# A change to a kernel

A Trainium2 kernel in raw Bass. Each change is traced through the code before it is run; then its result is given, and at the end why.

## The inputs

From the reference program:

~~~python
D_MODEL = 2048
BATCH = 1
SEQ = 256
DEPTH = 1
CHUNK = 64
HEAD_DIM = 128
SWA_Q_HEADS = 8
SWA_KV_HEADS = 2
WINDOW = 128
WINDOW_CHUNKS = WINDOW // CHUNK
SB_HEADS = 8
SB_BLOCK = 128
DN_HEADS = 8
DN_CONV = 4
SWA_Q_W = SWA_Q_HEADS * HEAD_DIM
SWA_KV_W = SWA_KV_HEADS * HEAD_DIM
SB_W = SB_HEADS * HEAD_DIM
DN_W = DN_HEADS * HEAD_DIM
IN_WIDTHS = (SWA_Q_W, SWA_KV_W, SWA_KV_W,
             SB_W, SB_W, SB_W,
             3 * DN_W, DN_HEADS, DN_HEADS, DN_W,
             D_MODEL, D_MODEL, D_MODEL)
N_IN = sum(IN_WIDTHS)
N_GROUPS = 4
EXPERTS_PER_GROUP = 8
N_EXPERTS = N_GROUPS * EXPERTS_PER_GROUP
TOP_K = 2
D_EXPERT = 512
MOE_BLOCK = 128
PLE_DIM = 256
kernel_name = "hybrid_swa_stickbreak_gdn_hiermoe"
~~~

The reference program's inputs, by name, type and shape:

~~~text
x: float32 [1, 256, 2048]
p: float32 [1, 1, 256, 256]
mix_norm: float32 [1, 2048]
w_in: float32 [1, 2048, 14864]
swa_q_norm: float32 [1, 128]
swa_k_norm: float32 [1, 128]
swa_sinks: float32 [1, 8]
sb_q_norm: float32 [1, 128]
sb_k_norm: float32 [1, 128]
dn_conv: float32 [1, 4, 3072]
dn_a_log: float32 [1, 8]
dn_dt_bias: float32 [1, 8]
dn_out_norm: float32 [1, 128]
w_branch_a: float32 [1, 1024, 2048]
w_branch_b: float32 [1, 1024, 2048]
w_branch_c: float32 [1, 1024, 2048]
w_out: float32 [1, 2048, 2048]
ffn_norm: float32 [1, 2048]
w_group: float32 [1, 2048, 4]
b_group: float32 [1, 4]
w_router: float32 [1, 2048, 32]
b_router: float32 [1, 32]
w_e_gate: float32 [1, 32, 2048, 512]
w_e_up: float32 [1, 32, 2048, 512]
w_e_down: float32 [1, 32, 512, 2048]
ple_norm: float32 [1, 2048]
w_ple_gate: float32 [1, 2048, 2048]
w_ple_proj: float32 [1, 256, 2048]
~~~

## The kernel

This version passes the check below. Parts that the changes do not touch are left out, as marked.

~~~python
import concourse.bass as bass
from concourse import mybir
from contextlib import ExitStack
F32 = mybir.dt.float32
F32R = mybir.dt.float32r
I32 = mybir.dt.int32
ALU = mybir.AluOpType
ACT = mybir.ActivationFunctionType
AX = mybir.AxisListType
ds = bass.ds
P = 128
D = 2048
KT = D // P
S = 256
TT = S // P
CH = 64
NCH = S // CH
NH = 8
# ... lines 19 to 23 left out
NE, NG, EPG = 32, 4, 8
# ... lines 25 to 30 left out
BIG = 1e30
F_NGC, F_BETA, F_BEG, F_KD, F_SINK, F_EGL, F_CONV = 0, 2, 4, 6, 8, 9, 13
# ... lines 33 to 35 left out
PAIRS, PRO = 4, 4
NG_U, NU, POOL_UNITS = 72, 88, 8
def gate_units(i):
    return range(4) if i == 0 else range(6 * i - 2, 6 * i + 2)
def branch_units(i):
    return range(6 * i + 8, 6 * i + 10) if i < 11 else range(70, 72)
# ... lines 42 to 47 stand in the diff
    ctx = ExitStack()
    with ctx:
        def sb(name, shape, dt=F32):
            return ctx.enter_context(nc.sbuf_tensor(name, shape, dt))
# ... lines 52 to 71 stand in the diff
                sems[name] = ctx.enter_context(nc.semaphore(name))
            return sems[name]
        def event(name, n):
            name, before = base.get(name, (name, 0))
            return sem(name), n + before
        ring_at = -(-nc.sbuf_base // 32) * 32
        ring = sb("ring", [P, 24576])
        x_tok_at = -(-nc.sbuf_base // 32) * 32
        x_tok = sb("x_tok", [P, TT, D])
        xnT_at = -(-nc.sbuf_base // 32) * 32
        xnT = sb("xnT", [P, KT, S])
        mo_at = -(-nc.sbuf_base // 32) * 32
        mo = sb("mo", [P, 10240])
        hp_at = -(-nc.sbuf_base // 32) * 32
        hp = sb("hp", [P, 4096])
# ... lines 87 to 99 left out
        sq_sb, r_sb, qk_sb, sq_dn, r_dn, qk_dn, vt_sw, pttt = (tmp(512) for _ in range(8))
        za, sp, am, smx, pT = (tmp(384) for _ in range(5))
        sq_sw, r_sw, q_sw, ez, pm, v_sw, decT, eG = (tmp(256) for _ in range(8))
        attnT, kbg, vb, kdec, nwT, vn, raw_z, raw_sw, raw_v, v_sb = (tmp(256) for _ in range(10))
        state = tmp(P)
        abw, abT = r_dn[:, 0:S], r_dn[:, S:2 * S]
        abw = abw.rearrange("p (t n) -> p t n", t=KT)
        v_sb = v_sb.rearrange("p (t n) -> p t n", t=TT)
        vt_sw = vt_sw.rearrange("p (g n) -> p g n", g=2)
        raw_sb = sb("raw_sb", [P, 2, S])
        raw_dn = sb("raw_dn", [P, 3, 3 + S])
        kT_sw = sb("kT_sw", [P, 2, S])
        hs = sb("hs", [P, F_CONV])
# ... lines 113 to 115 left out
        gt = q_sw[:, 0:128].rearrange("p (i n) -> p i n", i=8)
        rows = sb("rows", [1, 64])
        rb = sb("rb", [P, 64])
        gains = sb("gains", [P, 8])
        ng, ngf, ngp = sb("ng", [P, KT]), sb("ngf", [P, KT]), sb("ngp", [P, KT])
# ... lines 121 to 128 stand in the diff
        wr = sb("wr", [P, KT, NG + NE])
        lg = sb("lg", [P, TT, NG + NE])
# ... lines 131 to 137 left out
        jobs = sb("jobs", [1, 3, NE], I32)
# ... lines 139 to 142 left out
        swT = tail[:, 768:1024].rearrange("p (t s) -> p t s", t=TT)
        hh, hT, eg = tail[:, 1024:1152], tail[:, 1152:1280], tail[:, 1280:1408]
        ysb = raw_dn[:, :, :].rearrange("p a b -> p (a b)")[:, 0:512]
# ... lines 146 to 153 stand in the diff
        xl = nc.alloc_sbuf_tensor_at("xl", [P, KT, S], F32R, offset=xnT_at)
        wh = [nc.alloc_sbuf_tensor_at(f"wh{p}", [P, KT, P], F32R, offset=ring_at + 8192 * (PAIRS + p)) for p in range(PAIRS)]
        wl = [nc.alloc_sbuf_tensor_at(f"wl{p}", [P, KT, P], F32R, offset=ring_at + 8192 * p) for p in range(PAIRS)]
        h_hi = nc.alloc_sbuf_tensor_at("h_hi", [P, TT, KT, P], F32R, offset=xnT_at)
# ... lines 158 to 166 stand in the diff
        ol = nc.alloc_sbuf_tensor_at("ol", [P, 3, NH, S], F32R, offset=mo_at + 4 * 4096)
        mh = nc.alloc_sbuf_tensor_at("mh", [P, KT, S], F32R, offset=mo_at)
        ml = nc.alloc_sbuf_tensor_at("ml", [P, KT, S], F32R, offset=hp_at)
        esig = [ring[:, 22528 + 512 * t:23040 + 512 * t] for t in range(TT)]
        macc = [ring[:, 23552 + 512 * t:24064 + 512 * t] for t in range(TT)]
# ... lines 172 to 182 stand in the diff
        w_br_v = [w.rearrange("a (t p) n -> p (a t) n", p=P) for w in (w_branch_a, w_branch_b, w_branch_c)]
        w_out_v = w_out.rearrange("a (t p) n -> p (a t) n", p=P)
# ... lines 185 to 187 left out
        wpg_v = w_ple_gate.rearrange("a (t p) n -> p (a t) n", p=P)
        wpp_v = w_ple_proj.rearrange("a (t p) n -> p (a t) n", p=P)
        out_v = out.rearrange("a (t p) n -> p (a t) n", p=P)
# ... lines 191 to 195 left out
        def _(sp):
            sp.dma_start(x_tok[:], x.rearrange("a (t p) n -> p (a t) n", p=P)).then_inc(sem("x_in"), 16)
            sp.dma_start(ng[:], mix_norm.rearrange("a (t p) -> p (a t)", p=P)).then_inc(sem("ng_in"), 16)
# ... lines 199 to 226 left out
            def unit_load(u):
                if u < PAIRS:
                    sp.wait_ge(*event("tile_mm", 8 * NH + u + 1))
                else:
                    sp.wait_ge(*event("unit_mm", u - PAIRS + 1))
# ... lines 232 to 242 left out
                            of = w_br_v[b][:, k:k + 4, 512 * n:512 * n + 512]
                sp.dma_start(unit_slot[u % PAIRS], of).then_inc(sem(f"ufull{u % PAIRS}"), 16)
# ... lines 245 to 250 stand in the diff
                if i < 2:
                    return sp.dma_start(m_flat[i], weg_v[:, ds(e, 1), i * 4096:i * 4096 + 4096])
# ... lines 253 to 255 left out
            for i in (4, 5, 0, 2, 1, 3):
                if i == 4:
                    sp.wait_ge(*event("mT_lo", 8))
                elif i < 4:
# ... lines 260 to 284 stand in the diff
            pool.iota(ioi, pattern=[[1, NSLOT + WIN]], base=0, channel_multiplier=0)
            pool.memset(ident[:], 0.0)
# ... lines 287 to 293 stand in the diff
            sel_(out=ident[:], in_=ident[:], compare_op=ALU.not_equal, fill=1.0, base=0, pattern=[[-1, P]],
                 channel_multiplier=1).then_inc(sem("ident"), 1)
            sel_(out=negL[:], in_=nones[:], compare_op=ALU.is_ge, fill=0.0, base=0, pattern=[[-1, P]], channel_multiplier=1)
            sel_(out=upper[:], in_=ones[:], compare_op=ALU.is_gt, fill=0.0, base=0, pattern=[[1, P]], channel_multiplier=-1)
# ... lines 298 to 307 stand in the diff
            pool.memset(cumc[0:CH, CH:P], 0.0)
            pool.drain()
            pool.memset(sufc[CH:P, 0:CH], 0.0)
            pool.memset(masksw[CH:P, 1, CH:P], -BIG)
            pool.drain()
            pool.memset(masksw[0:CH, 0, CH:P], -BIG)
            pool.memset(masksw[0:CH, 2, CH:P], -BIG)
            pool.drain()
# ... lines 316 to 319 left out
            pool.drain().then_inc(sem("consts"), 1)
            def lo(p, t):
                pool.wait_ge(*event("w_hi", t + 1))
                pool.tensor_tensor(wl[p][:], slot[p], wh[p][:], ALU.subtract).then_inc(sem("w_lo"), 1)
# ... lines 324 to 328 left out
                                   xh[:, k:k + 4, t * P:t * P + P], ALU.subtract).then_inc(sem("x_lo"), 1)
# ... lines 330 to 332 left out
            pool.drain()
            pool.tensor_tensor(abl[:], abw, abh[:], ALU.subtract).then_inc(sem("ab_parts"), 1)
# ... lines 335 to 344 left out
                    .then_inc(sem("u_lo_pool"), 1)
            for t in range(TT):
# ... lines 347 to 364 stand in the diff
            pe.wait_ge(*event("ident", 1))
            def transposes(src, ready, evac, base):
                for i in range(8):
                    t, k = i // 4, 4 * (i % 4)
                    if i % 4 == 0:
                        pe.wait_ge(*event(ready, base // 4 + t + 1))
                    if i >= 4:
                        pe.wait_ge(*event(evac, base + i - 3))
                    for j in range(4):
                        m = pe.transpose(bank[2 + i % 4][:, j * P:j * P + P], src(t, k + j), ident[:])
                    m.then_inc(sem(evac + "_in"), 1)
            transposes(lambda t, k: x_n[:, t, k * P:k * P + P], "x_n", "xnT", 0)
            def tile(to, p, t, part=0, parts=1):
# ... lines 378 to 381 left out
                for i in range(part * n, part * n + n):
                    w_, x_, k = steps[i]
# ... lines 384 to 392 left out
            mm(bank[6][:, 0:60], ones[0:1, :], rows[0:1, 0:60], start=True, stop=True).then_inc(sem("rows_bc"), 1)
# ... lines 394 to 397 left out
            m.then_inc(sem("abT"), 1)
            pe.wait_ge(*event("abT_sb", 1))
# ... lines 400 to 402 left out
            m.then_inc(sem("ab_tok"), 1)
            for g in range(2):
                tile(bank[1][:, g * S:g * S + S], 2 + g, 2 + g).then_inc(sem("tile_mm"), 1)
            pe.wait_ge(*event("ksw_sq", 1))
            mm(bank[2][:], ones[:], sq_sb, start=True, stop=True).then_inc(sem("ksw_ss"), 1)
            pe.wait_ge(*event("v_raw", 1))
            for i in range(2 * TT):
# ... lines 410 to 417 stand in the diff
                    pe.wait_ge(*event("diag_bc", i - 1))
                mm(bank[4 + i % 2][:], ones[:], (cv if i % 2 == 0 else ex)[:, 0:512], start=True, stop=True)\
# ... lines 420 to 427 left out
            def mix(m, n, dense):
# ... lines 429 to 431 left out
                mm(bank[2][:], ones[:], sq_sb, start=True, stop=True).then_inc(sem("sb_ss"), 1)
# ... lines 433 to 550 left out
            def unit(u, to, hi, lo, k0, first, last, part=0, parts=1):
# ... lines 552 to 556 left out
                for j in range(part * n, part * n + n):
                    x_, w_, t, k = steps[j]
# ... lines 559 to 617 left out
            pe.wait_ge(*event("hT", 8))
            for t in range(TT):
                for k in range(KT):
# ... lines 621 to 626 stand in the diff
            mm(bank[7][:, 32:64], upper[:], O[:, 1, :], start=False, stop=False, skip_group_check=True)
            mm(bank[7][:, 32:64], ones[:], O[:, 0, :], start=False, stop=False, skip_group_check=True)
            mm(bank[6][0:NE, 128:256], O[:, 0, :], ones[:], start=True, stop=False)
            mm(bank[6][0:NE, 128:256], O[:, 1, :], ones[:], start=False, stop=True).then_inc(sem("counts"), 1)
# ... lines 631 to 636 left out
            mm(bank[2][:, 64:96], nwb, ident[0:NE, 0:NE], start=True, stop=True).then_inc(sem("slots"), 1)
# ... lines 638 to 646 left out
            def combine(v, t):
                if t == 0:
                    pe.wait_ge(*event("y", v))
                pe.wait_ge(*event("x2", 2 * v - 1 + t))
                for j in range(4):
                    m = mm(bank[4 + j][:], swT[32 * j:32 * j + 32, t, :], ysb[32 * j:32 * j + 32, :], start=True, stop=True)
                return m
# ... lines 654 to 667 left out
                        combine(v, i // 2).then_inc(sem("c_mm"), 1)
# ... lines 669 to 691 left out
            def expert(e, e1):
                more = pe.value_load(jobs[0:1, 0, ds(e, 1)], min_val=0, max_val=7)
                w0 = pe.value_load(jobs[0:1, 1, ds(e, 1)], min_val=0, max_val=64)
                with pe.If(more > 0):
# ... lines 696 to 744 stand in the diff
        def _(act):
            def f(out, in_, func, **kw):
                return act.activation(out, in_, func, **kw)
# ... lines 748 to 750 left out
            def inverse_root(to, of, scale):
                f(to, of, ACT.Ln, scale=scale, bias=epsb[:, 0:1])
                act.drain()
                return f(to, to, ACT.Exp, scale=-0.5)
            load_exp_ln()
            def mean_squares(ready):
                for t in range(TT):
                    f(dump, x_tok[:, t, :], ACT.Square, accum_out=rs2[:, t:t + 1])
                    act.drain()
                inverse_root(rs2[:, 4:6], rs2[:, 0:2], 1.0 / D).then_inc(sem(ready), 1)
# ... lines 761 to 763 left out
            def hi(h, s):
                p, before = s % PAIRS, 0 if isinstance(h, int) and h < 0 else 1 + 2 * h + s // PAIRS
                act.wait_ge(*event(f"full{p}", 16 * (before + 1)))
                f(wh[p][:], slot[p], ACT.Copy).then_inc(sem("w_hi"), 1)
# ... lines 768 to 772 left out
                f(xh[:, k:k + 4, t * P:t * P + P], xnT[:, k:k + 4, t * P:t * P + P], ACT.Copy).then_inc(sem("x_hi"), 1)
# ... lines 774 to 776 left out
            f(abT[0:16, :], bank[7][0:16, 0:S], ACT.Copy).then_inc(sem("abT_sb"), 1)
            act.wait_ge(*event("tile_mm", 2))
            f(sq_sb, bank[0][:], ACT.Square).then_inc(sem("ksw_sq"), 1)
            hi(0, 0)
            act.wait_ge(*event("ksw_ss", 1))
            inverse_root(r_sb, bank[2][:], 1.0 / P).then_inc(sem("ksw_rt"), 1)
            hi(0, 1)
            act.wait_ge(*event("tile_mm", 4))
            f(sq_dn, bank[1][:], ACT.Copy).then_inc(sem("v_raw"), 1)
            act.wait_ge(*event("vT", 1))
            f(vt_sw, bank[3][:].rearrange("p (g n) -> p g n", g=2), ACT.Copy).then_inc(sem("vt_sw"), 1)
# ... lines 788 to 794 left out
            f(gt[:, 1, :], gt[:, 1, :], ACT.Ln, bias=1.0).then_inc(sem("ab_sp"), 1)
# ... lines 796 to 798 left out
                .then_inc(sem("gc_exp"), 1)
# ... lines 800 to 805 left out
                .then_inc(sem("egl"), 1)
# ... lines 807 to 811 left out
            def mix(n, evac, hi, sigmoid_conv):
# ... lines 813 to 841 left out
                for t in range(TT):
                    f(kbg[:, t * P:t * P + P], bank[6][:, t * P:t * P + P], ACT.Copy, scale=hs[:, F_BEG + t:F_BEG + t + 1])
                    f(vb[:, t * P:t * P + P], bank[6][:, S + t * P:S + t * P + P], ACT.Copy,
                      scale=hs[:, F_BETA + t:F_BETA + t + 1])
                    i = f(kdec[:, t * P:t * P + P], bank[6][:, t * P:t * P + P], ACT.Copy,
                          scale=hs[:, F_KD + t:F_KD + t + 1])
# ... lines 848 to 920 left out
            def x1_squares(n):
                for t in range(TT):
                    act.wait_ge(*event("x1", 2 * n + t + 1))
                    f(dump[:, n * 512:n * 512 + 512], x_tok[:, t, n * 512:n * 512 + 512], ACT.Square,
                      accum_out=sm[:, 4 * t + n:4 * t + n + 1])
# ... lines 926 to 945 left out
            inverse_root(rs2[:, 4:6], rs2[:, 0:2], 1.0 / D).then_inc(sem("x1_rms"), 1)
# ... lines 947 to 953 left out
            act.drain().then_inc(sem("gexps"), 1)
            for k in range(1, KT, 2):
                act.wait_ge(*event("gather_mm", k + 1))
                act.wait_ge(*event("gathered", k))
                f(xs[:, k, 0:NSLOT], bank[2 + k % 4][:], ACT.Copy, scale=ngf[:, k:k + 1]).then_inc(sem("gathered"), 1)
            def window(v):
                act.wait_ge(*event("gate_mm", v))
                f(eg, bank[0][:, 0:P], ACT.Sigmoid).then_inc(sem("gate_sig"), 1)
                act.wait_ge(*event("swT_mm", v))
                f(swT, bank[2][:, 0:S].rearrange("p (t n) -> p t n", t=TT), ACT.Copy).then_inc(sem("swT"), 1)
                act.wait_ge(*event("hT_mm", v))
                f(hT, bank[2][:, S:S + P], ACT.Copy).then_inc(sem("hidT"), 1)
                act.wait_ge(*event("y_mm", v))
                f(ysb, bank[3][:], ACT.Copy).then_inc(sem("y"), 1)
            act.wait_ge(*event("jobs", 1))
            with act.Fori(0, NE) as e:
                more = act.value_load(jobs[0:1, 0, ds(e, 1)], min_val=0, max_val=7)
                w0 = act.value_load(jobs[0:1, 1, ds(e, 1)], min_val=0, max_val=64)
# ... lines 972 to 997 stand in the diff
            def nxt():
                dve.drain()
# ... lines 1000 to 1002 left out
            def evac_T(to, evac, g):
                for i in range(8):
                    t, k = i // 4, 4 * (i % 4)
                    dve.wait_ge(*event(evac + "_in", i + 1))
                    tt(to[:, k:k + 4, t * P:t * P + P], bank[2 + i % 4][:].rearrange("p (k n) -> p k n", k=4),
                       bc(g[:, k:k + 4].unsqueeze(2), [P, 4, P]), ALU.mult).then_inc(sem(evac), 1)
            dve.wait_ge(*event("x_rms", 1))
            for t in range(TT):
                ts(x_n[:, t, :], x_tok[:, t, :], rs2[:, 4 + t:5 + t], None, ALU.mult).then_inc(sem("x_n"), 1)
# ... lines 1012 to 1025 left out
                .then_inc(sem("kT_sw"), 1)
# ... lines 1027 to 1034 left out
            stt(g_(4), g_(2), -1.0, bc(gt[:, 3, 0:8].unsqueeze(1), [P, TT, 8]), ALU.mult, ALU.mult).then_inc(sem("g"), 1)
            dve.reciprocal(head[:, F_BETA:F_BETA + 2, :], g_(5))
            dve.wait_ge(*event("gc", 1))
            dve.tensor_copy(gt[:, 6:8, :].rearrange("p i n -> p (i n)"), bank[7][:, 0:32]).then_inc(sem("gc_sb"), 1)
            nxt()
            ts(head[:, F_NGC:F_NGC + 2, :], g_(6), -1.0, None, ALU.mult)
            dve.wait_ge(*event("gc_exp", 1))
            tt(head[:, F_BEG:F_BEG + 2, :], g_(1), head[:, F_BETA:F_BETA + 2, :], ALU.mult)
            def diag(i):
                t, hq, kind = i // 4, (i // 2) % 2, i % 2
                src = g_(6) if kind == 0 else head[:, F_BETA:F_BETA + 2, :]
                tt((cv, ex)[i % 2][:, 0:512].rearrange("p (h n) -> p h n", h=4),
                   bc(ident[:].unsqueeze(1), [P, 4, P]), bc(src[:, t, 4 * hq:4 * hq + 4].unsqueeze(2), [P, 4, P]),
                   ALU.mult).then_inc(sem("diag"), 1)
# ... lines 1049 to 1055 stand in the diff
                diag(i)
                if i >= 1:
                    j = i - 1
                    if j % 2 == 0:
                        dve.wait_ge(*event("Gb", j // 2 + 1))
                        dve.engine_nop().then_inc(sem("diag_bc"), 1)
# ... lines 1062 to 1066 left out
            dve.wait_ge(*event("egl", 1))
            dve.wait_ge(*event("vt_sw", 1))
            dve.drain().then_inc(sem("head"), 1)
# ... lines 1070 to 1085 left out
            def mix(n, next_tap, next_silu):
                one = ds(n - 1, 1)
                dve.drain()
# ... lines 1089 to 1094 left out
                    .then_inc(sem("sb_qk"), 1)
                dve.wait_ge(*event("dn_rt", n))
                stt(qk_dn[:, 0:S], cv[:, 0:S], HS, r_dn[:, 0:S], ALU.mult, ALU.mult)
# ... lines 1098 to 1104 stand in the diff
                stt(q_sw, raw_sw, gains[:, 6:7], r_sw, ALU.mult, ALU.mult).then_inc(sem("sw_q"), 1)
                dve.wait_ge(*event("sb_ln", n))
                stt(sp, bank[3][:, 0:384], 0.0, za, ALU.max, ALU.add)
                nxt()
                spd = sp.rearrange("p (b n) -> p b n", b=3)[:, 0:3:2, :]
                tt(spd, spd, bc(upper[:].unsqueeze(1), [P, 2, P]), ALU.mult).then_inc(sem("sb_sp"), 1)
# ... lines 1111 to 1116 left out
                ts(sm[:, 2:4], sm[:, 0:2], hs[:, F_SINK:F_SINK + 1], -1.0, ALU.max, ALU.mult).then_inc(sem("sw_max"), 1)
# ... lines 1118 to 1216 left out
                   ALU.mult).then_inc(sem("h_tok"), 1)
# ... lines 1218 to 1293 left out
            ts(jobs[0:1, 0, :], bank[2][0:1, 64:96], 1.0, None, ALU.subtract).then_inc(sem("jobs"), 1)
# ... lines 1295 to 1311 left out
            for k in range(0, KT, 2):
# ... lines 1313 to 1315 left out
                ts(xs[:, k, 0:NSLOT], bank[2 + k % 4][:], ngf[:, k:k + 1], None, ALU.mult).then_inc(sem("gathered"), 1)
            dve.wait_ge(*event("gathered", KT))
            dve.memset(swT, 0.0)
            dve.memset(ysb, 0.0)
# ... lines 1320 to 1325 stand in the diff
                    o = x_tok[:, t, j * 512:j * 512 + 512]
                    i = tt(o, o, bank[4 + j][:], ALU.add)
                i.then_inc(sem("x2"), 1)
            def window(v, c):
                dve.tensor_copy(xw, xs[:, :, ds(c, WIN)]).then_inc(sem("xw"), 1)
# ... lines 1331 to 1336 left out
                i.then_inc(sem("sw"), 1)
                nxt()
# ... lines 1339 to 1345 stand in the diff
                dve.tensor_copy(pw[:], posw[:, :, ds(e, 1)].rearrange("p a e -> p (a e)"))
                nxt()
                with dve.Fori(0, more + 1) as w:
# ... lines 1349 to 1380 stand in the diff
        "w_ple_proj"]
def kernel(**inputs):
# ... lines 1383 to 1395 left out
~~~

## The check

Each version is built for the chip and then run in the instruction-level simulator with its race detector on. The run must end, and the outputs must be finite and agree with the reference within bounds. A version can fail by a data race, a semaphore race, a deadlock, NaN or inf, wrong values, a read of memory that it has not written, or a refusal by the build. The simulator fills memory that was never written with NaN and refuses most reads of bytes that still belong to an earlier tile. The race detector takes semaphore waits and drains, with what follows from them, as order. Queue order serves between TensorE's matmuls and transposes, except in the row-tile case below; on another engine it does not order a compute instruction's write after an earlier compute instruction's read, whatever the distance. It also counts as data races, when nothing orders them, two engines on one PSUM bank and 32-partition quadrant, reads included; two matmuls from different row tiles of one tiling mode into one bank and quadrant; and two Pool instructions in which different Q7 cores both read or both write the same 16 partitions, the cores being counted from each operand's start partition. A wait on an engine's compute instruction covers its earlier compute instructions. Most reads of SBUF or PSUM bytes last written under another tensor's name are refused, padding included.

## Change 1, to the kernel above

~~~diff
--- before.py
+++ after.py
@@ -42,6 +42,10 @@
 def out_units(n):
     return range(NG_U + 4 * n, NG_U + 4 * n + 4)
 TRANSPOSE_AT = (26, 44, 62, 73)
+PL_PIECE = (0, 1, 3, 4)
+CHUNK_BANK = (0, 1, 2, 3, 4, 5, 0, 1)
+ACC_BANK = (6, 4, 2, 0)
+CHUNK_ORDER = (0, 1, 4, 5, 2, 3, 6, 7)
 def hybrid_trunk(nc, x, p, mix_norm, w_in, swa_q_norm, swa_k_norm, swa_sinks, sb_q_norm, sb_k_norm, dn_conv,
                  dn_a_log, dn_dt_bias, dn_out_norm, w_branch_a, w_branch_b, w_branch_c, w_out, ffn_norm, w_group,
                  b_group, w_router, b_router, w_e_gate, w_e_up, w_e_down, ple_norm, w_ple_gate, w_ple_proj, out):
@@ -52,20 +56,16 @@
         sems = {}
         base = {name: (group, i) for group, names in (
             ("pool_step", ("iota", "ident", "consts")),
-            ("pe_step", ("rows_bc", "abT", "ab_tok", "ksw_ss", "vT", "gc", "logits", "counts", "slots", "pT_mm")),
-            ("act_step", ("x_rms", "abT_sb", "ksw_sq", "ksw_rt", "v_raw", "vt_sw", "ab_sp", "gc_exp", "egl", "x1_rms", "gexps",
-                          "x3_rms")),
+            ("pe_step", ("rows_bc", "abT", "ab_tok", "ksw_ss", "vT", "gc", "logits", "pT_mm", "counts", "slots")),
+            ("act_step", ("x_rms", "abT_sb", "ksw_sq", "ksw_rt", "v_raw", "vt_sw", "ab_sp", "gc_exp", "egl", "x1_rms", "gexps")),
             ("dve_step", ("eps", "rb", "kT_sw", "ab_v", "g", "gc_sb", "maxes", "chosen", "windows", "jobs", "sel",
-                          "x2_all", "pT"))) for i, name in enumerate(names)}
-        base.update(h_tok=("x_n", 2), x3n=("x_n", 4), hT=("xnT", 8), hT_in=("xnT_in", 8), x3T=("xnT", 16),
-                    x3T_in=("xnT_in", 16))
+                          "pT"))) for i, name in enumerate(names)}
+        base.update(h_tok=("x_n", 2), hT=("xnT", 8), hT_in=("xnT_in", 8), x3T_in=("xnT_in", 16))
         for b in range(PAIRS):
             base[f"ufull{b}"] = (f"full{b}", 16 * (1 + 2 * NH))
         base["u_hi"], base["u_lo_pool"] = ("w_hi", PRO + 8 * NH), ("w_lo", PRO + 8 * NH)
-        for b in range(4):
+        for b in PL_PIECE:
             base[f"plfull{b}"] = (f"mfull{b}", 16 * NE)
-        base["x3_hi"], base["x3_lo"] = ("x_hi", 8), ("x_lo", 8)
-        base["p_hi"], base["p_lo"] = ("w_hi", PRO + 8 * NH + NU), ("w_lo", PRO + 8 * NH + POOL_UNITS)
         def sem(name):
             name = base.get(name, (name, 0))[0]
             if name not in sems:
@@ -121,8 +121,10 @@
         rs2 = sb("rs2", [P, 8])
         convw = sb("convw", [P, 24, 4])
         epsb = sb("epsb", [P, 1])
-        ident, ones, nones, negL, upper, capdn, nmask, cumc, sufc = (
-            sb(n, [P, P]) for n in ("ident", "ones", "nones", "negL", "upper", "capdn", "nmask", "cumc", "sufc"))
+        ident, ones, nones, negL, upper = (sb(n, [P, P]) for n in ("ident", "ones", "nones", "negL", "upper"))
+        scan_masks = sb("scan_masks", [P, 4 * P])
+        capdn, nmask, cumc, sufc = (scan_masks[:, P * i:P * i + P] for i in range(4))
+        pin = scan_masks[:].rearrange("p (j n) -> p j n", j=2)
         capsb, masksw = sb("capsb", [P, 3, P]), sb("masksw", [P, 3, P])
         iota = sb("iota", [P, NSLOT + WIN])
         ioi = xnT[:, :, :].rearrange("p t s -> p (t s)")[:, 0:NSLOT + WIN].bitcast(I32)
@@ -146,8 +148,6 @@
         pple = xnT[:, :, :].rearrange("p t s -> p (t s)").rearrange("p (t n) -> p t n", t=TT)
         h_tok = hp[:, :].rearrange("p (t k c) -> p t k c", t=TT, k=KT)
         x_n = hp[:, :].rearrange("p (t n) -> p t n", t=TT)
-        x3T = hp[:, :].rearrange("p (t s) -> p t s", t=KT)
-        x3n = mo[:, 0:4096].rearrange("p (t n) -> p t n", t=TT)
         dump = mo[:, 4096:6144]
         unit_slot = [ring[:, 2048 * i:2048 * i + 2048].rearrange("p (t n) -> p t n", t=4) for i in range(PAIRS)]
         xh = nc.alloc_sbuf_tensor_at("xh", [P, KT, S], F32R, offset=x_tok_at)
@@ -158,9 +158,9 @@
         h_lo = nc.alloc_sbuf_tensor_at("h_lo", [P, TT, KT, P], F32R, offset=hp_at)
         sel = nc.alloc_sbuf_tensor_at("sel", [P, TT, NSLOT], F32R, offset=mo_at + 4 * KT * (NSLOT + WIN))
         x3h = nc.alloc_sbuf_tensor_at("x3h", [P, KT, S], F32R, offset=mo_at + 4 * 4096)
-        x3l = nc.alloc_sbuf_tensor_at("x3l", [P, KT, S], F32R, offset=hp_at)
-        plh = [nc.alloc_sbuf_tensor_at(f"plh{i}", [P, KT, 256], F32R, offset=ring_at + 16384 * (4 + i)) for i in range(2)]
-        pll = [nc.alloc_sbuf_tensor_at(f"pll{i}", [P, KT, 256], F32R, offset=ring_at + 16384 * i) for i in range(4)]
+        x3l = nc.alloc_sbuf_tensor_at("x3l", [P, KT, S], F32R, offset=mo_at)
+        plh = [nc.alloc_sbuf_tensor_at(f"plh{i}", [P, 8, 512], F32R, offset=o) for i, o in enumerate((hp_at, ring_at + 16384 * 2))]
+        pll = [nc.alloc_sbuf_tensor_at(f"pll{i}", [P, 8, 512], F32R, offset=ring_at + 16384 * PL_PIECE[i]) for i in range(4)]
         abh, abl = (nc.alloc_sbuf_tensor_at(n, [P, KT, 16], F32R, offset=mo_at + 4 * o) for n, o in (("abh", 8192), ("abl", 8448)))
         uh, ul = ([w[:].rearrange("p t n -> p (t n)").rearrange("p (k n) -> p k n", k=4) for w in ws] for ws in (wh, wl))
         oh = nc.alloc_sbuf_tensor_at("oh", [P, 3, NH, S], F32R, offset=ring_at + 4 * 16384)
@@ -172,11 +172,11 @@
         m_flat = [ring[:, 4096 * i:4096 * i + 4096].rearrange("p (a n) -> p a n", a=1) for i in range(6)]
         m_gu = [ring[:, 4096 * i:4096 * i + 4096].rearrange("p (t n) -> p t n", t=8) for i in range(4)]
         m_down = [ring[:, 4096 * i:4096 * i + 4096].rearrange("p (a t n) -> p a t n", a=1, t=2) for i in (4, 5)]
-        PN, NPL = 256, D // 256
-        pl_slot = [ring[:, 4096 * i:4096 * i + 4096].rearrange("p (t n) -> p t n", t=KT) for i in range(4)]
-        pe_e = [mo[:, 8192 + 256 * i:8448 + 256 * i] for i in range(2)]
+        NPL = 8
+        pl_slot = [ring[:, 4096 * i:4096 * i + 4096].rearrange("p (t n) -> p t n", t=8) for i in PL_PIECE]
+        pe_e = [mo[:, 8192 + 512 * i:8704 + 512 * i] for i in range(2)]
+        dump3 = ring[:, 20480:22528]
         wpp = hp[:, :].rearrange("p (t n) -> p t n", t=2)
-        pin = raw_sb
         bank = [ctx.enter_context(nc.psum_tensor(f"bank{i}", [P, 512], F32)) for i in range(8)]
         ab_psum = bank[6][:, 64:96].rearrange("p (t n) -> p t n", t=TT)
         w_in_v = w_in.rearrange("a (t p) n -> p (a t) n", p=P)
@@ -245,6 +245,9 @@
             for u in range(NU):
                 unit_load(u)
                 if u == 74:
+                    for j in range(TT):
+                        sp.dma_start(pin[:, j, :], p.rearrange("l a (t p) n -> p (l a t) n", p=P)[:, j, :])\
+                            .then_inc(sem("p_in"), 16)
                     sp.wait_ge(*event("unit_mm", gate_units(11)[3] + 1))
                     sp.dma_start(x_tok[:], x.rearrange("a (t p) n -> p (a t) n", p=P)).then_inc(sem("x_in"), 16)
             def expert_piece(i, e):
@@ -260,25 +263,24 @@
                     sp.wait_ge(*event("unit_mm", NU - 2 + 2 * (i % 2)))
                 expert_piece(i, 0).then_inc(sem(f"mfull{i}"), 16)
             sp.wait_ge(*event("gathered", KT))
-            for j in range(TT):
-                sp.dma_start(pin[:, j, :], p.rearrange("l a (t p) n -> p (l a t) n", p=P)[:, j, :]).then_inc(sem("p_in"), 16)
-            sp.dma_start(wpp[:], wpp_v).then_inc(sem("p_in"), 16)
+            sp.dma_start(wpp[:], wpp_v).then_inc(sem("wpp_in"), 16)
             with sp.Fori(1, NE) as e:
                 for i in range(6):
                     sp.wait_ge(*event(f"mused{i}", e))
                     expert_piece(i, e).then_inc(sem(f"mfull{i}"), 16)
-            for j in range(NPL):
-                if j < 4:
-                    sp.wait_ge(*event(f"mused{j}", NE))
+            for u in range(NPL):
+                if u < 4:
+                    sp.wait_ge(*event(f"mused{PL_PIECE[u]}", NE))
                 else:
-                    sp.wait_ge(*event("gple_done", 2 * (j - 4) + 2))
-                sp.dma_start(pl_slot[j % 4], wpg_v[:, :, j * PN:j * PN + PN]).then_inc(sem(f"plfull{j % 4}"), 16)
-            for j in range(NPL):
-                for t in range(TT):
-                    sp.wait_ge(*event("result", 2 * j + t + 1))
-                    sp.dma_start(out_v[:, t, j * PN:j * PN + PN], x_tok[:, t, j * PN:j * PN + PN])\
+                    sp.wait_ge(*event("ple_used", u - 3))
+                n, k = u // 2, 8 * (u % 2)
+                sp.dma_start(pl_slot[u % 4], wpg_v[:, k:k + 8, n * 512:n * 512 + 512]).then_inc(sem(f"plfull{PL_PIECE[u % 4]}"), 16)
+            for n in range(4):
+                for t in range(TT):
+                    sp.wait_ge(*event("result", 2 * n + t + 1))
+                    sp.dma_start(out_v[:, t, n * 512:n * 512 + 512], x_tok[:, t, n * 512:n * 512 + 512])\
                       .then_inc(sem("stored"), 16)
-            sp.wait_ge(*event("stored", 16 * NPL * TT))
+            sp.wait_ge(*event("stored", 16 * 8))
         @block.gpsimd
         def _(pool):
             sel_ = pool.affine_select
@@ -287,7 +289,7 @@
             pool.memset(ones[:], 1.0)
             pool.memset(nones[:], -1.0)
             pool.memset(capsb[:], 0.0)
-            pool.memset(capdn[:], 0.0)
+            pool.memset(capdn, 0.0)
             pool.memset(masksw[:], 0.0)
             pool.drain()
             pool.tensor_copy(iota[:], ioi).then_inc(sem("iota"), 1)
@@ -298,10 +300,10 @@
             for b in (0, 2):
                 sel_(out=capsb[:, b, :], in_=capsb[:, b, :], compare_op=ALU.is_gt, fill=-BIG, base=0,
                      pattern=[[1, P]], channel_multiplier=-1)
-            sel_(out=capdn[:], in_=capdn[:], compare_op=ALU.is_ge, fill=-BIG, base=0, pattern=[[1, P]], channel_multiplier=-1)
-            sel_(out=nmask[:], in_=nones[:], compare_op=ALU.is_gt, fill=0.0, base=0, pattern=[[1, P]], channel_multiplier=-1)
-            sel_(out=cumc[:], in_=ones[:], compare_op=ALU.is_ge, fill=0.0, base=0, pattern=[[1, P]], channel_multiplier=-1)
-            sel_(out=sufc[:], in_=ones[:], compare_op=ALU.is_gt, fill=0.0, base=0, pattern=[[-1, P]], channel_multiplier=1)
+            sel_(out=capdn, in_=capdn, compare_op=ALU.is_ge, fill=-BIG, base=0, pattern=[[1, P]], channel_multiplier=-1)
+            sel_(out=nmask, in_=nones[:], compare_op=ALU.is_gt, fill=0.0, base=0, pattern=[[1, P]], channel_multiplier=-1)
+            sel_(out=cumc, in_=ones[:], compare_op=ALU.is_ge, fill=0.0, base=0, pattern=[[1, P]], channel_multiplier=-1)
+            sel_(out=sufc, in_=ones[:], compare_op=ALU.is_gt, fill=0.0, base=0, pattern=[[-1, P]], channel_multiplier=1)
             pool.drain()
             pool.memset(capdn[0:CH, CH:P], -BIG)
             pool.memset(nmask[0:CH, CH:P], 0.0)
@@ -347,18 +349,6 @@
                 pool.wait_ge(*event("h_hi", t + 1))
                 pool.tensor_tensor(h_lo[:, t, :, :], h_tok[:, t, :, :], h_hi[:, t, :, :], ALU.subtract)\
                     .then_inc(sem("h_lo"), 1)
-            def ple_lo(j):
-                pool.wait_ge(*event("p_hi", j + 1))
-                pool.tensor_tensor(pll[j % 4][:], pl_slot[j % 4], plh[j % 2][:], ALU.subtract).then_inc(sem("p_lo"), 1)
-            ple_lo(0)
-            ple_lo(1)
-            for i in range(8):
-                t, k = i // 4, 4 * (i % 4)
-                pool.wait_ge(*event("x3_hi", i + 1))
-                pool.tensor_tensor(x3l[:, k:k + 4, t * P:t * P + P], x3T[:, k:k + 4, t * P:t * P + P],
-                                   x3h[:, k:k + 4, t * P:t * P + P], ALU.subtract).then_inc(sem("x3_lo"), 1)
-            for j in range(2, NPL):
-                ple_lo(j)
         @block.tensor
         def _(pe):
             mm = pe.matmul
@@ -410,8 +400,8 @@
                 m = pe.transpose(bank[3][:, i * P:i * P + P], sq_dn[:, i * P:i * P + P], ident[:])
             m.then_inc(sem("vT"), 1)
             pe.wait_ge(*event("g", 1))
-            mm(bank[7][:, 0:16], cumc[:], gt[:, 4, :], start=True, stop=True)
-            mm(bank[7][:, 16:32], sufc[:], gt[:, 4, :], start=True, stop=True).then_inc(sem("gc"), 1)
+            mm(bank[7][:, 0:16], cumc, gt[:, 4, :], start=True, stop=True)
+            mm(bank[7][:, 16:32], sufc, gt[:, 4, :], start=True, stop=True).then_inc(sem("gc"), 1)
             for i in range(8):
                 pe.wait_ge(*event("diag", i + 1))
                 if i >= 2:
@@ -621,6 +611,11 @@
                     m = mm(bank[6][:, t * 36:t * 36 + 36], xnT[:, k, t * P:t * P + P], wr[:, k, :],
                            start=(k == 0), stop=(k == KT - 1))
             m.then_inc(sem("logits"), 1)
+            pe.wait_ge(*event("p_in", 32))
+            for j in range(2):
+                for t in range(TT):
+                    m = pe.transpose(bank[0][:, (2 * j + t) * P:(2 * j + t) * P + P], pin[:, t, j * P:j * P + P], ident[:])
+            m.then_inc(sem("pT_mm"), 1)
             pe.wait_ge(*event("chosen", 1))
             O = rt[:, 6]
             mm(bank[7][:, 0:32], upper[:], O[:, 0, :], start=True, stop=False, skip_group_check=True)
@@ -696,49 +691,85 @@
                     with pe.Fori(0, more) as w:
                         window(w0 + w + 1, e1 * 16, False)
                 window(w0 + more + 1, e1 * 16, True)
+            def ple_part(n):
+                for t in range(TT):
+                    for j in range(2):
+                        m = mm(bank[t][:], kT_sw[:, j, t * P:t * P + P], wpp[:, j, ds(n * 512, 512)],
+                               start=(j == 0), stop=(j == 1))
+                m.then_inc(sem("pple_mm"), 1)
             pe.wait_ge(*event("jobs", 1))
-            with pe.Fori(0, NE) as e:
+            expert(0, 1)
+            pe.wait_ge(*event("pT", 1))
+            pe.wait_ge(*event("wpp_in", 16))
+            ple_part(0)
+            with pe.Fori(1, 4) as e:
+                expert(e, e + 1)
+                ple_part(e)
+            with pe.Fori(4, NE) as e:
                 expert(e, e + 1)
             more = pe.value_load(jobs[0:1, 0, NE - 1:NE], min_val=0, max_val=7)
             w0 = pe.value_load(jobs[0:1, 1, NE - 1:NE], min_val=0, max_val=64)
+            def last_rows(i):
+                t, j = i // 4, i % 4
+                if i >= 6:
+                    pe.wait_ge(*event("x3_lo", i - 5))
+                mm(bank[CHUNK_BANK[i]][:], swT[32 * j:32 * j + 32, t, :], ysb[32 * j:32 * j + 32, :], start=True, stop=True)\
+                    .then_inc(sem("last_mm"), 1)
+            def chunk_T(i):
+                t, j = i // 4, i % 4
+                pe.wait_ge(*event("x2_last", i + 1))
+                for k in range(4):
+                    m = pe.transpose(bank[CHUNK_BANK[i]][:, k * P:k * P + P],
+                                     x_tok[:, t, (4 * j + k) * P:(4 * j + k) * P + P], ident[:])
+                m.then_inc(sem("x3T_in"), 1)
+            def ple_mm(u, t, product, ks=range(8), first=False, last=False):
+                x_, w_ = ((x3h, plh[u % 2]), (x3l, plh[u % 2]), (x3h, pll[u % 4]))[product]
+                for k in ks:
+                    m = mm(bank[ACC_BANK[u // 2] + t][:], x_[:, 8 * (u % 2) + k, t * P:t * P + P], w_[:, k, :],
+                           start=(first and k == 0), stop=(last and k == 7))
+                return m
+            pe.wait_ge(*event("y", w0 + more + 2))
+            pe.wait_ge(*event("x2", 2 * (w0 + more) + 3))
+            for i in range(6):
+                last_rows(i)
+            for i in range(6):
+                chunk_T(i)
+            last_rows(6)
+            last_rows(7)
+            for q in range(4):
+                u, ks = q // 2, range(4 * (q % 2), 4 * (q % 2) + 4)
+                pe.wait_ge(*event("p_hi", q + 1))
+                if q == 1:
+                    chunk_T(6)
+                    chunk_T(7)
+                for product in range(2):
+                    for t in range(TT):
+                        pe.wait_ge(*event(("x3_hi", "x3_lo")[product], CHUNK_ORDER.index(4 * t + q) + 1))
+                        m = ple_mm(u, t, product, ks, first=(q == 0 and product == 0))
+                if q % 2:
+                    m.then_inc(sem("plh_used"), 1)
+            for u in range(2):
+                pe.wait_ge(*event("p_lo", u + 1))
+                for t in range(TT):
+                    m = ple_mm(u, t, 2, last=(u == 1))
+                m.then_inc(sem("ple_used"), 1)
+            for u in range(2, NPL - 1):
+                pe.wait_ge(*event("p_hi", 2 * u + 2))
+                for product in range(3):
+                    if product == 2:
+                        pe.wait_ge(*event("p_lo", u + 1))
+                    for t in range(TT):
+                        m = ple_mm(u, t, product, first=(u % 2 == 0 and product == 0), last=(u % 2 == 1 and product == 2))
+                    if product == 1:
+                        m.then_inc(sem("plh_used"), 1)
+                m.then_inc(sem("ple_used"), 1)
+            pe.wait_ge(*event("p_hi", 16))
             for t in range(TT):
-                combine(w0 + more + 2, t).then_inc(sem("c_mm"), 1)
-            pe.wait_ge(*event("p_in", 48))
-            for j in range(2):
-                for t in range(TT):
-                    m = pe.transpose(bank[0][:, (2 * j + t) * P:(2 * j + t) * P + P], pin[:, t, j * P:j * P + P], ident[:])
-            m.then_inc(sem("pT_mm"), 1)
-            pe.wait_ge(*event("pT", 1))
-            for i in range(8):
-                n, t = i // 2, i % 2
-                if i >= 4:
-                    pe.wait_ge(*event("pple", i - 3))
-                for j in range(2):
-                    m = mm(bank[i % 4][:], kT_sw[:, j, t * P:t * P + P], wpp[:, j, n * 512:n * 512 + 512],
-                           start=(j == 0), stop=(j == 1))
-                m.then_inc(sem("pple_mm"), 1)
-            pe.wait_ge(*event("pple", 8))
-            transposes(lambda t, k: x3n[:, t, k * P:k * P + P], "x3n", "x3T", 0)
-            for i in range(NPL * TT):
-                j, t = i // TT, i % TT
-                b, rows_ = bank[4 + (i + 2) % 4][:, 0:PN], slice(t * P, t * P + P)
-                if t == 0:
-                    pe.wait_ge(*event("p_hi", j + 1))
-                if i >= 4:
-                    pe.wait_ge(*event("ple_sig", i - 3))
-                if i < TT:
-                    pe.wait_ge(*event("x3_hi", 4 * t + 4))
-                for k in range(KT):
-                    mm(b, x3h[:, k, rows_], plh[j % 2][:, k, :], start=(k == 0), stop=False)
-                if t == 0:
-                    pe.wait_ge(*event("p_lo", j + 1))
-                for k in range(KT):
-                    mm(b, x3h[:, k, rows_], pll[j % 4][:, k, :], start=False, stop=False)
-                if i < TT:
-                    pe.wait_ge(*event("x3_lo", 4 * t + 4))
-                for k in range(KT):
-                    m = mm(b, x3l[:, k, rows_], plh[j % 2][:, k, :], start=False, stop=(k == KT - 1))
-                m.then_inc(sem("gple_done"), 1)
+                for product in range(3):
+                    if product == 2:
+                        pe.wait_ge(*event("p_lo", 8))
+                    m = ple_mm(NPL - 1, t, product, last=(product == 2))
+                m.then_inc(sem("ple_used"), 1)
         def bc(ap, shape):
             return ap.to_broadcast(shape)
         @block.scalar
@@ -972,26 +1003,50 @@
                 with act.Fori(0, more + 1) as w:
                     window(w0 + w + 1)
                 act.drain().then_inc(sem("mused5"), 1)
-            def ple_hi(j):
-                act.wait_ge(*event(f"plfull{j % 4}", 16 * (j // 4 + 1)))
-                f(plh[j % 2][:], pl_slot[j % 4], ACT.Copy).then_inc(sem("p_hi"), 1)
+            def chunk_hi(i):
+                t, j = i // 4, i % 4
+                act.wait_ge(*event("x3T_in", i + 1))
+                f(x3h[:, 4 * j:4 * j + 4, t * P:t * P + P], bank[CHUNK_BANK[i]][:].rearrange("p (k n) -> p k n", k=4), ACT.Copy)\
+                    .then_inc(sem("x3_hi"), 1)
+            def ple_hi(q):
+                u, half = q // 2, q % 2
+                if half == 0:
+                    act.wait_ge(*event(f"plfull{PL_PIECE[u % 4]}", 16 * (u // 4 + 1)))
+                    if u >= 2:
+                        act.wait_ge(*event("plh_used", u - 1))
+                        act.wait_ge(*event("p_lo", u - 1))
+                for k in range(4 * half, 4 * half + 4):
+                    i = f(plh[u % 2][:, k, :], pl_slot[u % 4][:, k, :], ACT.Copy,
+                          scale=ngp[:, 8 * (u % 2) + k:8 * (u % 2) + k + 1])
+                i.then_inc(sem("p_hi"), 1)
+            chunk_hi(0)
+            chunk_hi(1)
             ple_hi(0)
+            chunk_hi(4)
+            chunk_hi(5)
             ple_hi(1)
+            chunk_hi(2)
+            chunk_hi(3)
+            chunk_hi(6)
+            chunk_hi(7)
+            ple_hi(2)
+            ple_hi(3)
             load_exp_ln()
-            act.wait_ge(*event("x2_all", 1))
-            mean_squares("x3_rms")
-            for i in range(8):
-                t, k = i // 4, 4 * (i % 4)
-                act.wait_ge(*event("x3T", i + 1))
-                f(x3h[:, k:k + 4, t * P:t * P + P], x3T[:, k:k + 4, t * P:t * P + P], ACT.Copy).then_inc(sem("x3_hi"), 1)
-            for i in range(NPL * TT):
-                j, t = i // TT, i % TT
-                act.wait_ge(*event("gple_done", i + 1))
-                if i >= 2:
-                    act.wait_ge(*event("result", i - 1))
-                f(pe_e[i % 2], bank[4 + (i + 2) % 4][:, 0:PN], ACT.Sigmoid).then_inc(sem("ple_sig"), 1)
-                if t == 1 and j + 2 < NPL:
-                    ple_hi(j + 2)
+            for t in range(TT):
+                f(dump3, x_tok[:, t, :], ACT.Square, accum_out=rs2[:, t:t + 1])
+                act.drain()
+            inverse_root(rs2[:, 4:6], rs2[:, 0:2], 1.0 / D)
+            act.drain()
+            for q in range(4, 8):
+                ple_hi(q)
+            for n in range(4):
+                for t in range(TT):
+                    act.wait_ge(*event("ple_used", 2 * n + 2 if n < 3 else 8 + t))
+                    if n:
+                        act.wait_ge(*event("result", 2 * n - 1 + t))
+                    f(pe_e[t], bank[ACC_BANK[n] + t][:], ACT.Sigmoid, scale=rs2[:, 4 + t:5 + t]).then_inc(sem("ple_sig"), 1)
+                for q in range(4 * n + 8, min(4 * n + 12, 2 * NPL)):
+                    ple_hi(q)
         @block.vector
         def _(dve):
             tt, ts, stt = dve.tensor_tensor, dve.tensor_scalar, dve.scalar_tensor_tensor
@@ -1049,7 +1104,7 @@
             def neg_beta(i):
                 t, hq = i // 4, (i // 2) % 2
                 tt(nBb[:, 4 * hq:4 * hq + 4, t * P:t * P + P], bank[5][:].rearrange("p (h n) -> p h n", h=4),
-                   bc(nmask[:].unsqueeze(1), [P, 4, P]), ALU.mult).then_inc(sem("diag_bc"), 1)
+                   bc(nmask.unsqueeze(1), [P, 4, P]), ALU.mult).then_inc(sem("diag_bc"), 1)
             for i in range(8):
                 if i >= 2:
                     dve.wait_ge(*event("diag_mm", i - 1))
@@ -1098,7 +1153,7 @@
                 tt(qk_dn[:, S:2 * S], cv[:, S:2 * S], r_dn[:, S:2 * S], ALU.mult).then_inc(sem("dn_qk"), 1)
                 G = Gb[:, one, :].rearrange("p a s -> p (a s)")
                 for t in range(TT):
-                    i = stt(decT[:, t * P:t * P + P], G[:, t * P:t * P + P], hs[:, F_NGC + t:F_NGC + t + 1], capdn[:],
+                    i = stt(decT[:, t * P:t * P + P], G[:, t * P:t * P + P], hs[:, F_NGC + t:F_NGC + t + 1], capdn,
                             ALU.add, ALU.min)
                 i.then_inc(sem("dn_diff"), 1)
                 dve.wait_ge(*event("sw_rt", n))
@@ -1320,6 +1375,10 @@
             dve.drain().then_inc(sem("y"), 1)
             dve.engine_nop().then_inc(sem("hidden"), 1)
             dve.engine_nop().then_inc(sem("x2"), 1)
+            def projected(n):
+                dve.wait_ge(*event("pple_mm", n + 1))
+                for t in range(TT):
+                    dve.tensor_copy(pple[:, t, ds(n * 512, 512)], bank[t][:])
             def add(v, t):
                 dve.wait_ge(*event("c_mm", 2 * v - 1 + t))
                 for j in range(4):
@@ -1339,7 +1398,7 @@
                 dve.wait_ge(*event("up_mm", v))
                 tt(hh, eg, bank[1][:, 0:P], ALU.mult).then_inc(sem("hidden"), 1)
                 add(v, 1)
-            with dve.Fori(0, NE) as e:
+            def expert(e):
                 more = dve.value_load(jobs[0:1, 0, ds(e, 1)], min_val=0, max_val=7)
                 w0 = dve.value_load(jobs[0:1, 1, ds(e, 1)], min_val=0, max_val=64)
                 c0 = dve.value_load(jobs[0:1, 2, ds(e, 1)], min_val=0, max_val=NSLOT)
@@ -1349,32 +1408,55 @@
                     c = nc.s_assert_within(c0 + w * WIN, 0, NSLOT, skip_runtime_bounds_check_because=
                                            "a window starts before its expert's last slot")
                     window(w0 + w + 1, c)
-            more = dve.value_load(jobs[0:1, 0, NE - 1:NE], min_val=0, max_val=7)
-            w0 = dve.value_load(jobs[0:1, 1, NE - 1:NE], min_val=0, max_val=64)
-            for t in range(TT):
-                add(w0 + more + 2, t)
-            dve.drain().then_inc(sem("x2_all"), 1)
             dve.wait_ge(*event("pT_mm", 1))
             dve.tensor_copy(kT_sw[:].rearrange("p j s -> p (j s)"), bank[0][:]).then_inc(sem("pT"), 1)
-            def projected(i):
-                n, t = i // 2, i % 2
-                dve.wait_ge(*event("pple_mm", i + 1))
-                dve.tensor_copy(pple[:, t, n * 512:n * 512 + 512], bank[i % 4][:]).then_inc(sem("pple"), 1)
-            for i in range(3):
-                projected(i)
-            dve.wait_ge(*event("x3_rms", 1))
-            for t in range(TT):
-                ts(x3n[:, t, :], x_tok[:, t, :], rs2[:, 4 + t:5 + t], None, ALU.mult).then_inc(sem("x3n"), 1)
-            for i in range(3, 8):
-                projected(i)
-            evac_T(x3T, "x3T", ngp)
-            for i in range(NPL * TT):
-                j, t = i // TT, i % TT
-                c = slice(j * PN, j * PN + PN)
-                dve.wait_ge(*event("ple_sig", i + 1))
-                tt(pe_e[i % 2], pe_e[i % 2], pple[:, t, c], ALU.mult)
-                nxt()
-                tt(x_tok[:, t, c], x_tok[:, t, c], pe_e[i % 2], ALU.add).then_inc(sem("result"), 1)
+            expert(0)
+            projected(0)
+            with dve.Fori(1, 4) as e:
+                expert(e)
+                projected(e)
+            with dve.Fori(4, NE) as e:
+                expert(e)
+            def chunk_add(i):
+                t, j = i // 4, i % 4
+                o = x_tok[:, t, j * 512:j * 512 + 512]
+                dve.wait_ge(*event("last_mm", i + 1))
+                tt(o, o, bank[CHUNK_BANK[i]][:], ALU.add).then_inc(sem("x2_last"), 1)
+            def chunk_lo(i):
+                t, j = i // 4, i % 4
+                hi = x3h[:, 4 * j:4 * j + 4, t * P:t * P + P]
+                dve.wait_ge(*event("x3_hi", CHUNK_ORDER.index(i) + 1))
+                tt(x3l[:, 4 * j:4 * j + 4, t * P:t * P + P], bank[CHUNK_BANK[i]][:].rearrange("p (k n) -> p k n", k=4), hi,
+                   ALU.subtract).then_inc(sem("x3_lo"), 1)
+            def ple_lo(u):
+                for k in range(8):
+                    if k % 4 == 0:
+                        dve.wait_ge(*event("p_hi", 2 * u + k // 4 + 1))
+                    i = stt(pll[u % 4][:, k, :], pl_slot[u % 4][:, k, :], ngp[:, 8 * (u % 2) + k:8 * (u % 2) + k + 1],
+                            plh[u % 2][:, k, :], ALU.mult, ALU.subtract)
+                i.then_inc(sem("p_lo"), 1)
+            for i in range(6):
+                chunk_add(i)
+            chunk_lo(0)
+            chunk_lo(1)
+            chunk_add(6)
+            chunk_add(7)
+            for i in CHUNK_ORDER[2:]:
+                chunk_lo(i)
+            def result(n):
+                for t in range(TT):
+                    c = slice(n * 512, n * 512 + 512)
+                    dve.wait_ge(*event("ple_sig", 2 * n + t + 1))
+                    tt(pe_e[t], pe_e[t], pple[:, t, c], ALU.mult)
+                    nxt()
+                    tt(x_tok[:, t, c], x_tok[:, t, c], pe_e[t], ALU.add).then_inc(sem("result"), 1)
+            for u in range(4):
+                ple_lo(u)
+            for n in range(4):
+                result(n)
+                for u in (2 * n + 4, 2 * n + 5):
+                    if u < NPL:
+                        ple_lo(u)
 _INS = ["x", "p", "mix_norm", "w_in", "swa_q_norm", "swa_k_norm", "swa_sinks", "sb_q_norm", "sb_k_norm", "dn_conv",
         "dn_a_log", "dn_dt_bias", "dn_out_norm", "w_branch_a", "w_branch_b", "w_branch_c", "w_out", "ffn_norm",
         "w_group", "b_group", "w_router", "b_router", "w_e_gate", "w_e_up", "w_e_down", "ple_norm", "w_ple_gate",
~~~

### Trace

1. Hunks in order.
 - Constants `PL_PIECE`, `CHUNK_BANK`, `ACC_BANK`, `CHUNK_ORDER`.
 - Semaphore bases: `pT_mm` moves before `counts`; `x3_rms` and `x2_all` go; `x3_hi`, `x3_lo`, `p_hi`, `p_lo` become own semaphores; `plfull` covers pieces 0, 1, 3, 4.
 - Four masks become views of `scan_masks`, aliased by `pin`.
 - `x3l` at `mo_at`, `plh[0]` on `hp`, `plh[1]` on ring piece 2, `pll` on 0, 1, 3, 4; `dump3` in piece 5.
 - SP: `p` loaded at u == 74, `wpp_in`, eight half-K weight pieces, eight stores.
 - Pool: the PLE low parts go.
 - PE: `pin` transposes after the logits, `ple_part` after experts 0 to 3, a chunked tail.
 - ACT and DVE: matching tails; the norm becomes the sigmoid's scale, and `ngp` goes into the weights.

2. Grouped semaphores. PE increments `logits`, then `pT_mm`, then `counts` and `slots`, which is the new list order. `pT` follows `sel` on DVE. Only the final ACT name was dropped. `x3T_in` has base 16, after two groups of eight. Counts agree.

3. `pin` overwrites masks. Could `capdn` still be read? The DMA follows `unit_load(74)`, which waits `unit_mm` 71, so units 0 to 70 are done. `branch_units(11)` is `range(70, 72)`, and unit 70 is a branch product over head outputs; the last head's output comes after its `decT`, hence after the `capdn` read. The operand lines of `unit` are partly left out, but this dependence is of data. `cumc`, `sufc` and `nmask` are read before the heads. The two `p_in` DMAs are waited for only at their total, 32, so a shared count is harmless.

4. Bank 0 holds the transposed `p` until DVE's `dve.tensor_copy(kT_sw..., bank[0][:]).then_inc(sem("pT"), 1)`. PE runs `expert(0, 1)` before waiting `pT`. Does the gate matmul overwrite bank 0 first? Its input is `xw`, and DVE makes `xw` only inside `expert(0)`, after the copy. A wait on `xw` covers the copy. The window's own wait line is left out, but is needed by the unchanged kernel too. The gather's printed banks are 2 to 5.

5. `ple_part(n)` writes banks 0 and 1. Earlier readers include ACT's sigmoid (bank 0) and DVE's `hidden` product (bank 1); PE needs `hidden` to go on to `hT`, and that product reads `eg`. DVE then does `projected(n)` waiting `pple_mm` n+1: 1 for n=0, 2 to 4 in the loop. The next `xw` follows those reads, so the next gate matmul does too. `ds(n * 512, 512)` ends at 2048 for n=3. `wpp` is loaded into `hp` after `gathered` KT, when `h_lo` is finished, and `wpp_in` 16 is waited for.

6. `pple` is now written during the experts, in `xnT`'s bytes. `h_hi` there was last read by the gather, which DVE passed with `gathered` KT. Where `tail` lies is in left-out lines; nothing printed places it in `xnT`.

7. Entry to the tail. Let V = w0+more+1 windows. `y` reaches 1+V = w0+more+2; `x2` reaches 1+2V = 2(w0+more)+3. Both match the new waits. They cover ACT's reads of banks 0, 2, 3 and DVE's of 1, 4, 5. They also order the last `add` before `chunk_add`, through `last_mm`, so the same-engine read of `x_tok` is covered.

8. Row tiles: `last_rows` 0 to 5 use six distinct banks. Chunks 4 and 5 use row tiles 0 and 1 on banks 4 and 5, the same pairing as `combine`'s `bank[4 + j]`. Chunk 6 (row tile 2) reuses bank 0 of row tile 0. It waits `x3_lo` 1, a chain through `chunk_add(0)`, `chunk_T(0)`, `chunk_hi(0)` and `chunk_lo(0)`; chunk 7 waits 2. Could separate `last_mm` increments arrive out of order? The Trainium skill's TensorE page says matmuls complete in program order even across tiles, so the count names the right one.

9. Chunk order. ACT issues chunks 0, 1, 4, 5, 2, 3, 6, 7; DVE makes low parts in the same order. PE at q=0 waits `x3_hi` 1 and 3, q=1 2 and 4, q=2 5 and 7, q=3 6 and 8. Each is `index + 1`.

10. Is there a cycle? ACT's `ple_hi(0)` needs `plfull0`, which SP fills after `mused0`. PE q=0 needs `x3_lo` 3, which on DVE follows `chunk_add(6)` and `(7)`; PE issued those `last_rows` earlier. PE q=1 waits `p_hi` 2, on ACT before `chunk_hi(6)`, and only then issues `chunk_T(6)`. ACT reaches `chunk_hi(6)` without any wait on q=1's sums. No cycle.

11. Accumulator banks. n=0 uses 6 and 7, free since routing. n=1 uses 4 and 5, whose last readers are `chunk_lo(4)`, `(5)`; PE waited `x3_lo` 4. n=2 uses 2 and 3, covered by `x3_lo` 7. n=3 uses 0 and 1, covered by 8. Each start is product 0, k 0 of the even half; each stop is product 2, k 7 of the odd one. Interleaved groups lie in different banks.

12. Weight reuse. `plh[0]` is overwritten for u=2 after `plh_used` 1 (both products that read it) and `p_lo` 1 (DVE's read). The third product reads only `pll`. u=4 reloads piece 0 after `ple_used` 1, and ACT waits `plfull0` 32. Middle trip u=5: `plh_used` 4, `p_lo` 4. Last u=7: `plh_used` 6, `p_lo` 6, piece 4 after `ple_used` 4. `ple_lo` writes `pll` over `pl_slot` in place, each k after ACT's `p_hi` for that half; DVE reads that k as `ring` before writing it. Names hold.

13. The long cycle: ACT n=0 waits `ple_used` 2, makes two sigmoids, then high parts 4 and 5. DVE does `ple_lo` 0 to 3 first, none of which needs a result; then `result(0)`, then low parts 4 and 5. ACT n=1 waits `ple_used` 4, which needs only `p_lo` 4. High parts 6, 7 wait `p_lo` 5, 6, supplied after `result(0)`. n=3 waits `ple_used` 8 and 9: 2+5+2 increments. Every edge points backward.

14. Does the first `plh[0]` write meet `wpp` reads? ACT has waited `x3T_in`, after all `ple_part` matmuls. `plh[1]` and `dump3` likewise follow the last expert. `x3l` takes floats 0 to 4095 of `mo`, `x3h` 4096 to 8191, `pe_e` 8192 to 9215; `xs` and `sel` are dead by then. `rs2` is written, drained, and drained again after `inverse_root`; the `x_tok` squares follow `x3T_in` 8, hence `x2_last` 8. `pe_e[t]` is reused after `result` 2n-1+t.

15. Values: sigmoid(rms · Σ x·(g·W)) equals the old normalised product, with high·high, low·high, high·low as before. ACT reads `ngp` without its own wait, but behind PE and DVE; the removed lines held no load wait for it. Stores: eight times 16, matching the final wait. The masks' total size is unchanged, and `capdn[0:CH, CH:P]` still slices an AP.

16. No fault was found in the printed lines. The riskiest access is the reuse of banks 0 and 1 for chunks 6 and 7, closed by `pe.wait_ge(*event("x3_lo", i - 5))`. The remaining doubt is the unseen place of `tail` and the register-held matmul operand. The forecast is a pass.

Verdict before the run: it passes the check (chance of passing: 77 in 100).

### Result

The version passed the check. It also gave the right result on a Trainium2 chip.

## Why change 1 passed

A near version failed with a data race:

~~~text
RaceCondition: Single-core race (core 0)
WRITE(plh0_64) without proper synchronization with prior op READ(plh0_64) which is DVE instruction #1218, but this WRITE is only synchronized with DVE instructions through #1213.
Prior Instruction I-8271 : DVE TensorScalarPtr wait:S[p_hi]>=1 out=[dt.float32r@pll0_66_set:[[4096, 128], [1, 512]]] in=[dt.float32@ring_set:[[24576, 128], [1, 512]], dt.float32@ngp_set:[[16, 128], [1, 1]], dt.float32r@plh0_64_set:[[4096, 128], [1, 512]]] op0=AluOpType.mult reverse0=False op1=AluOpType.subtract reverse1=False apply_transpose=False is_tensor_scalar_addr=False is_scalar_tensor_tensor=True is_tensor_tensor_scan=False negate_second_output=False 
[cut]
~~~

From that version to this one:

~~~diff
--- before.py
+++ after.py
@@ -1015,4 +1015,5 @@
                     if u >= 2:
                         act.wait_ge(*event("plh_used", u - 1))
+                        act.wait_ge(*event("p_lo", u - 1))
                 for k in range(4 * half, 4 * half + 4):
                     i = f(plh[u % 2][:, k, :], pl_slot[u % 4][:, k, :], ACT.Copy,
~~~

The riskiest reuse is `plh[0]`, written for u=0 and again for u=2. Two engines read the first copy: PE in products 0 and 1, and DVE in `ple_lo(0)`, which reads `plh[u % 2][:, k, :]`. Before u=2, ACT runs `act.wait_ge(*event("plh_used", u - 1))`, value 1, for PE, and `act.wait_ge(*event("p_lo", u - 1))`, value 1, for DVE. `p_lo` rises on the last of the eight k pieces, so value 1 covers all eight reads.

The near version lacks the second wait. Its message names DVE #1218, a read of `plh0_64` with `p_hi>=1` and output `pll0_66`: the k=0 piece of `ple_lo(0)`. The writer is cut off; likely it is the first Copy of `ple_hi(4)`. DVE order reaches it only through PE: `plh_used` 1 follows q=1, which waited `x3_lo` 4, that is `chunk_lo(5)`. Between that and `ple_lo(0)` DVE issues chunk_lo(2), (3), (6) and (7), which fits #1213 against #1218 (likely).

The rule stands under The check: the detector takes waits and drains as order. PE having finished with a buffer does not show that DVE has read it. The chip run reported is of the passing version; no chip run of the near version is shown.

The trace in hindsight. The forecast was right. Step 12 decided it: it names both waits and both readers of `plh`, though step 16 ranked the bank reuse as riskiest.
Step 2, "Only the final ACT name was dropped", holds of `act_step` alone: `x2_all` also left `dve_step`, moving `pT` up one place.
Step 7, "DVE's of 1, 4, 5": `add` reads `bank[4 + j]` for four j, so 6 and 7 too, and `projected` reads `bank[t]`, so bank 0 as well.
Step 11, banks 6 and 7 "free since routing": `combine` writes them throughout the experts; the `x2` wait of 2(w0+more)+3 frees them.
Steps 3 to 6 rested partly on left-out lines (unit operands, the `xw` and `hidden` waits, where `tail` lies); the pass settles these for the simulator, and so the register-held operand of `ple_part`.

To carry over. When a double-buffered operand gains a reader on a second engine, check that the overwrite waits for each reader's last use, since one reader's count need not cover the other.
